# A change to a kernel

A Trainium2 kernel in Tile. Each change is traced through the code before it is run; then its result is given, and at the end why.

## The inputs

From the reference program:

~~~python
D_MODEL = 1024
BATCH = 1
SEQ = 128
DEPTH = 2
DEC_BATCH = 1
DEC_SEQ = 1024
PAST_LEN = 128
GRID_W = 64
N_EVEN = (DEPTH + 1) // 2
N_ODD = DEPTH // 2
EPS = 1e-6
H_A = 4
DH_A = D_MODEL // 8
W_A = H_A * DH_A
CHUNK_A = 128
FORGET_BIAS = 3.0
HQ_B = 8
HKV_B = 2
G_B = HQ_B // HKV_B
DH_B = D_MODEL // 16
W_B = HQ_B * DH_B
QBLOCK = 128
ROPE_THETA = 10000.0
H_C = 16
DH_C = D_MODEL // 16
W_C = H_C * DH_C
WIN_R_MAX = 8
WIN_C = 16
EVEN_SIZES = (W_A, W_A, W_A, W_A, 4 * H_A, W_B, HKV_B * DH_B, HKV_B * DH_B, W_A + W_B)
IN_EVEN = 4 * W_A + 4 * H_A + W_B + 2 * HKV_B * DH_B + W_A + W_B
IN_ODD = 4 * W_C
kernel_name = 'hybrid_mlstm_gqa_natten_diffusion_step'
_drawn_inputs = setup_inputs
def setup_inputs(seed: int = 0) -> dict:
    key = jax.random.key(seed)
    ks = jax.random.split(key, 32)
    nrm = lambda k, shape, s=1.0: s * jax.random.normal(k, shape, jnp.float32)
    gate_offset = jnp.tile(jnp.repeat(jnp.array([0.0, FORGET_BIAS], jnp.float32), H_A), 2)
    return {
        'x_prompt': nrm(ks[0], (BATCH, SEQ, D_MODEL)),
        'x_sample': nrm(ks[1], (DEC_BATCH, DEC_SEQ, D_MODEL)),
        'state_mlstm_C': nrm(ks[2], (DEC_BATCH, N_EVEN, 2, H_A, DH_A, DH_A), 0.1),
        'state_mlstm_n': nrm(ks[3], (DEC_BATCH, N_EVEN, 2, H_A, DH_A), 0.1),
        'state_mlstm_m': nrm(ks[4], (DEC_BATCH, N_EVEN, 2, H_A)),
        'cache_gqa_k': nrm(ks[5], (DEC_BATCH, N_EVEN, HKV_B, PAST_LEN, DH_B)),
        'cache_gqa_v': nrm(ks[6], (DEC_BATCH, N_EVEN, HKV_B, PAST_LEN, DH_B)),
        'cache_na_k': nrm(ks[7], (DEC_BATCH, N_ODD, H_C, PAST_LEN, DH_C)),
        'cache_na_v': nrm(ks[8], (DEC_BATCH, N_ODD, H_C, PAST_LEN, DH_C)),
        'c': nrm(ks[9], (DEC_BATCH, D_MODEL)),
        'c_ctx': nrm(ks[10], (D_MODEL,)),
        'w_mod': nrm(ks[11], (DEPTH, D_MODEL, 3 * D_MODEL), 0.5 * D_MODEL ** -0.5),
        'b_mod': nrm(ks[12], (DEPTH, 3 * D_MODEL), 0.01),
        'g_pre': 1.0 + nrm(ks[13], (DEPTH, D_MODEL), 0.05),
        'g_post': 1.0 + nrm(ks[14], (DEPTH, D_MODEL), 0.05),
        'w_in_ab': nrm(ks[15], (N_EVEN, D_MODEL, IN_EVEN), D_MODEL ** -0.5),
        'b_gates_ab': gate_offset + nrm(ks[16], (N_EVEN, 4 * H_A), 0.1),
        'g_hnorm_a': 1.0 + nrm(ks[17], (N_EVEN, W_A), 0.05),
        'g_qnorm_b': 1.0 + nrm(ks[18], (N_EVEN, DH_B), 0.05),
        'g_knorm_b': 1.0 + nrm(ks[19], (N_EVEN, DH_B), 0.05),
        'w_out_ab': nrm(ks[20], (N_EVEN, W_A + W_B, D_MODEL), (W_A + W_B) ** -0.5),
        'w_in_c': nrm(ks[21], (N_ODD, D_MODEL, IN_ODD), D_MODEL ** -0.5),
        'rpb_c': nrm(ks[22], (N_ODD, H_C, 2 * WIN_R_MAX - 1, 2 * WIN_C - 1), 0.1),
        'w_out_c': nrm(ks[23], (N_ODD, W_C, D_MODEL), W_C ** -0.5),
    }
def setup_inputs(seed=0):
    import zlib
    import numpy as np
    out = dict(_drawn_inputs(seed))
    spreads = {}
    factors = {'state_mlstm_C': 5.92,
     'state_mlstm_n': 21.922,
     'state_mlstm_m': 6.874,
     'cache_gqa_k': 8.0,
     'cache_gqa_v': 6.962,
     'g_post': 2.746,
     'g_hnorm_a': 4.561,
     'g_qnorm_b': 8.0,
     'rpb_c': 4.813}
    for name, (base, spread) in spreads.items():
        noise = np.random.default_rng([zlib.crc32(name.encode()), seed]).standard_normal(out[name].shape)
        drawn = base * np.exp(spread * noise) if base else spread * noise
        out[name] = __import__('jax').numpy.asarray(drawn.astype(out[name].dtype))
    for name, factor in factors.items():
        out[name] = (out[name] * factor).astype(out[name].dtype)
    return out
~~~

## The kernel

This version passes the check below. Parts that the changes do not touch are left out, as marked.

~~~python
from contextlib import ExitStack, contextmanager
import numpy as np
import concourse.bass as bass
import concourse.tile as tile
from concourse import mybir
from concourse._compat import with_exitstack
F32 = mybir.dt.float32
F32R = mybir.dt.float32r
AF = mybir.ActivationFunctionType
ALU = mybir.AluOpType
AX = mybir.AxisListType
PSUM = bass.MemoryType.PSUM
DRAM = bass.MemoryType.DRAM
P = 128
D = 1024
KB = D // P
T = 1152
NT = 9
NC = 3
CW = 384
HA = 4
DHB = 64
EPS = 1e-6
NEG = -1e30
NSLOT = 34
BANKS = {"pj": 2, "s": 3, "tr": 1, "ptr": 1, "o": 1}
TOKG = ((2576, 256, "kv"), (2064, 256, "q0"), (2320, 256, "q1"))
def chunk_order(d):
    return list(range(8)) if d == 0 else list(range(7, -1, -1))
class Kern:
    def __init__(self, ctx, tc, a, dbg):
        self.tc, self.nc, self.a, self.dbg = tc, tc.nc, a, dbg
        mk = lambda n, **k: ctx.enter_context(tc.tile_pool(name=n, bufs=1, **k))
        self.cp = mk("const")
        self.up = mk("slots")
        self.wp = mk("stage")
        self.sp = mk("small")
        self.dp = mk("scratch", space=DRAM)
        self.pp = mk("psum", space=PSUM)
        self.uid = 0
        self.flip = 0
        self.turn = self.turn5 = 0
    @contextmanager
    def phase(self, n, *tags):
        with self.tc.tile_pool(name=self.name(n), bufs=1, reuse_waits="tile") as tp:
            self.tp = tp
            for t in tags:
                self.t(*t)
            yield
    def name(self, n):
        self.uid += 1
        return f"{n}_{self.uid}"
    def u(self, shape, dt=F32, n="u"):
        return self.up.tile(shape, dt, tag="u", bufs=NSLOT, name=self.name(n))
    def ytile(self):
        return self.up.tile([P, T], F32, tag="y", bufs=1, name=self.name("y"))
    def st(self, shape, dt=F32, n="st"):
        return self.wp.tile(shape, dt, tag="st", bufs=3, name=self.name(n))
    def t(self, tag, bufs, shape, dt=F32):
        return self.tp.tile(shape, dt, tag=tag, bufs=bufs, name=self.name(tag))
    def sm(self, w, n="sm"):
        return self.sp.tile([P, w], F32, tag=f"sm{(w + 15) // 16}", bufs=16, name=self.name(n))
    def const(self, shape, n, dt=F32):
        return self.cp.tile(shape, dt, tag=n, name=n)
    def ps(self, tag, dt=F32):
        return self.pp.tile([P, 512], dt, tag=tag, bufs=BANKS[tag], name=self.name(tag))
    def evac(self, out, in_):
        self.flip ^= 1
        if self.flip:
            self.nc.scalar.copy(out, in_)
        else:
            self.nc.vector.tensor_copy(out, in_)
    def flipped(self, out, in_):
        self.nc.tensor.transpose(out, in_, self.ident)
    def split(self, hi, lo, src, eng_hi=None, eng_lo=None):
        nc = self.nc
        if eng_hi is nc.vector:
            nc.vector.tensor_copy(hi, src)
        else:
            nc.scalar.copy(hi, src)
        (eng_lo or nc.gpsimd).tensor_tensor(lo, src, hi.bitcast(F32), ALU.subtract)
    def weights(self, src, vec=False):
        nc = self.nc
        raw = self.wp.tile([P, D], F32, tag="raw", bufs=2, name=self.name("raw"))
        nc.sync.dma_start(raw, src)
        hi = self.u([P, D], F32R, "whi")
        lo = self.u([P, D], F32R, "wlo")
        self.split(hi, lo, raw, eng_lo=nc.vector if vec else None)
        return hi, lo
    def rstd(self, out, ss, n):
        nc = self.nc
        w = ss.shape[-1]
        nc.gpsimd.tensor_scalar(out, ss, 1.0 / n, EPS, ALU.mult, ALU.add)
        nc.gpsimd.tensor_tensor(out, out, self.mhalf[:, :w], ALU.pow)
    def setup(self):
# ... lines 96 to 107 left out
        pt = self.ps("tr")
# ... lines 109 to 120 left out
        self.csd = self.dp.tile([2 * KB, P], F32, name="csd")
        nc.vector.tensor_scalar(sl, sl, 0.5, None, ALU.mult)
        pt = self.ps("tr")
# ... lines 124 to 127 left out
        self.x1d = self.dp.tile([T, D], F32, name="x1d")
        self.ggd = self.dp.tile([2, KB, 2, P], F32, name="ggd")
        self.rbd = self.dp.tile([2, NT, 8, P], F32, name="rbd")
        self.yd = self.dp.tile([8, P, T], F32, name="yd")
        self.gzd = self.dp.tile([4, P, T], F32, name="gzd")
    def mod_group(self, g):
        nc, a = self.nc, self.a
        pm = self.ps("pj")
        for q in range(4):
            wm = self.u([P, 2, 512], n="wm")
# ... lines 138 to 145 left out
    def mod_first(self, kind):
        nc = self.nc
        m = self.const([P, KB, 2], f"mod0{kind}")
        for g in range(2):
            acc = self.mod_group(2 * kind + g)
            p2 = self.ps("tr")
            for j in range(4):
                nc.tensor.matmul(p2[:, 2 * j : 2 * j + 2], acc[:, j * P : (j + 1) * P], self.sel, start=True, stop=True)
            nc.vector.tensor_copy(m[:, 4 * g : 4 * g + 4, :], p2[:, 0:8].rearrange("p (b r) -> p b r", r=2))
        self.mod_end(m, 0, kind)
        return m
    def mod_end(self, m, l, kind):
# ... lines 158 to 162 left out
        if kind == 2:
            nc.vector.tensor_tensor(m, m, col(84 + 8 * l), ALU.mult)
            pt = self.ps("ptr")
            nc.tensor.transpose(pt[:16, :P], m.rearrange("p k r -> p (k r)"), self.ident)
            rows = self.st([16, P], n="gr")
            nc.vector.tensor_copy(rows, pt[:16, :P])
            nc.sync.dma_start(self.ggd[l].rearrange("k r p -> (k r) p"), rows)
    def mods_rest(self):
# ... lines 171 to 173 left out
        for hf in range(2):
            cb = self.t("cb", 1, [P, 2, 512])
            nc.sync.dma_start(cb.rearrange("p r (k f) -> p r k f", f=P), self.csd.rearrange("(o r k) f -> o r k f", o=1, r=2)[:, :, 4 * hf : 4 * hf + 4, :].to_broadcast([P, 2, 4, P]))
            for q in range(16):
                w = self.wp.tile([P, 2, 512], F32, tag="raw", bufs=2, name=self.name("wm"))
                nc.sync.dma_start(w.rearrange("p b k -> p (b k)"), a["w_modT"][hf, q])
                for b in range(2):
                    for r in range(2):
                        nc.vector.tensor_tensor_reduce(junk, w[:, b, :], cb[:, r, :], 1.0, 0.0, ALU.mult, ALU.add, mp[:, hf, q // 4, 2 * (q % 4) + b, r : r + 1])
                yield
        for j, (l, kind) in enumerate(((0, 2), (1, 0), (1, 1), (1, 2))):
            m = self.const([P, KB, 2], f"mod{l}{kind}")
            nc.vector.tensor_tensor(m, mp[:, 0, j], mp[:, 1, j], ALU.add)
# ... lines 187 to 189 left out
    def chunk(self, n):
        return [(self.u([P, 3, CW], F32R, n + "h"), self.u([P, 3, CW], F32R, n + "l")) for _ in range(3)]
    def norm_in(self, xt, tmp, xn):
        nc = self.nc
        ss = self.sm(1)
        nc.scalar.activation(tmp, xt, AF.Square, accum_out=ss)
        rs = self.sm(1)
        self.rstd(rs, ss, D)
        nc.vector.tensor_scalar(xn, xt, rs, None, ALU.mult)
    def norm_out(self, l, h, i, xn, full):
        nc = self.nc
        r = 0 if i < 8 else 1
        sh, sc = self.shift[l], self.scale[l]
        for g in range(2):
            pt = self.ps(("tr", "ptr")[g])
            for j in range(4):
                k = 4 * g + j
                self.flipped(pt[:, j * P : (j + 1) * P], xn[:, k * P : (k + 1) * P])
            for j in range(4):
                k = 4 * g + j
                o, s1, s2 = pt[:, j * P : (j + 1) * P], sc[:, k, r : r + 1], sh[:, k, r : r + 1]
                if j % 2:
                    nc.scalar.activation(full[:, k, :], o, AF.Identity, scale=s1, bias=s2)
                else:
                    nc.vector.tensor_scalar(full[:, k, :], o, s1, s2, ALU.mult, ALU.add)
        o = (i % 3) * P
        for kt, (hh, hl) in enumerate(h[i // 3]):
            n = 3 if kt < 2 else 2
            f = full[:, 3 * kt : 3 * kt + n, :]
            self.split(hh[:, :n, o : o + P], hl[:, :n, o : o + P], f, eng_lo=(nc.gpsimd, nc.vector, nc.vector)[kt])
    def act(self, h, k, c, lo=0, hi=CW):
        hh, hl = h[c][k // 3]
        return hh[:, k % 3, lo:hi], hl[:, k % 3, lo:hi]
    def feat(self, h, w, evac, chunks=range(NC)):
        nc = self.nc
        whi, wlo = w
        for c in chunks:
            ps = self.ps("pj")
            for k in range(KB):
                hh, hl = self.act(h, k, c)
                a, b = whi[:, k * P : (k + 1) * P], wlo[:, k * P : (k + 1) * P]
                nc.tensor.matmul(ps[:, :CW], a, hh, start=k == 0, stop=False)
                nc.tensor.matmul(ps[:, :CW], a, hl, start=False, stop=False)
                nc.tensor.matmul(ps[:, :CW], b, hh, start=False, stop=k == KB - 1)
            evac(c, ps[:, :CW])
    def tok(self, h, i, rhs, width):
        nc = self.nc
        ps = self.ps("pj")
        c, o = i // 3, (i % 3) * P
        for k in range(KB):
            hh, hl = self.act(h, k, c, o, o + P)
            a, b = rhs(k)
            nc.tensor.matmul(ps[:, :width], hh, a, start=k == 0, stop=False)
            nc.tensor.matmul(ps[:, :width], hh, b, start=False, stop=False)
            nc.tensor.matmul(ps[:, :width], hl, a, start=False, stop=k == KB - 1)
        return ps[:, :width]
    def silu_gate(self, out, ps):
        nc = self.nc
        th = self.st([P, CW], n="th")
        nc.scalar.activation(th, ps, AF.Tanh, scale=0.5)
        nc.gpsimd.tensor_scalar(th, th, 0.5, 0.5, ALU.mult, ALU.add)
        nc.vector.tensor_tensor(out, th, ps, ALU.mult)
    def gates_proj(self, h):
        nc, a = self.nc, self.a
        raw = self.st([P, KB, 16], n="graw")
        nc.sync.dma_start(raw.rearrange("p a b -> p (a b)"), a["w_gate"])
        wg = self.u([P, KB, 64], F32R, "wg")
        nc.vector.memset(wg.bitcast(F32), 0.0)
        self.split(wg[:, :, 0:16], wg[:, :, 32:48], raw)
        gT = self.u([16, T], n="gT")
        def run(c):
            ps = self.ps("pj")
            for k in range(KB):
                hh, hl = self.act(h, k, c)
                nc.tensor.matmul(ps[:64, :CW], wg[:, k, :], hh, start=k == 0, stop=False)
                nc.tensor.matmul(ps[:64, :CW], wg[:, k, :], hl, start=False, stop=k == KB - 1)
            cross = self.st([16, CW], n="cross")
            nc.scalar.copy(cross, ps[32:48, :CW])
            for o, x, y in self.rows(gT, c, ps[0:16, :CW], cross):
                nc.vector.tensor_tensor(o, x, y, ALU.add)
        return gT, run
    def gates(self, gT):
# ... lines 272 to 276 left out
        line = self.t("line", 1, [1, 5, 72])
# ... lines 278 to 281 left out
        pt = self.ps("tr")
        for i in range(NT):
            nc.tensor.transpose(pt[:, i * 16 : (i + 1) * 16], gT[:, i * P : (i + 1) * P], self.ident[:16, :16])
        gt = tk[:, 0:144].rearrange("p (a b) -> p a b", b=16)
        nc.vector.tensor_copy(gt.rearrange("p a b -> p (a b)"), pt[:, : NT * 16])
        pr = self.ps("tr")
        nc.tensor.matmul(pr[:, : NT * 16], self.rev, gt.rearrange("p a b -> p (a b)"), start=True, stop=True)
        prv = pr[:, : NT * 16].rearrange("p (a b) -> p a b", b=16)
        rows = []
        asm = tk[:, 144:288].rearrange("p (q a b) -> p q a b", q=2, b=8)
# ... lines 292 to 295 left out
        for kind in range(2):
            pt = self.ps("tr")
            nc.tensor.transpose(pt[:72, :P], asm[:, kind].rearrange("p a b -> p (a b)"), self.ident)
            r = next(g72)
            nc.vector.tensor_scalar(r, pt[:72, :P], bg[:72, kind : kind + 1], None, ALU.add)
            rows.append(r)
        li, fg = rows
        lf = next(g72)
        nc.vector.scalar_tensor_tensor(lf, fg, -1.0, fg, ALU.mult, ALU.min)
        nc.scalar.activation(lf, lf, AF.Exp)
        nc.scalar.activation(lf, lf, AF.Ln, bias=1.0)
        nc.vector.scalar_tensor_tensor(lf, fg, 0.0, lf, ALU.min, ALU.subtract)
        cst = next(g72)
        b = next(g72)
        nc.vector.memset(cst, 1.0)
        nc.vector.tensor_tensor_scan(b, cst, lf, 0.0, ALU.mult, ALU.add)
        A, WK, F, M, W = (q5[:, j, :] for j in range(5))
# ... lines 313 to 319 left out
        pc = self.ps("tr")
# ... lines 321 to 326 left out
        for s, order in dirs:
            nc.vector.tensor_copy(minn[:, order[0], s], m0[:, s])
        for i in range(NT):
            for s, order in dirs:
                c = order[i] if i < 8 else 8
                if i != 7:
                    nc.vector.tensor_tensor(mout[:, c, s], minn[:, c, s], amax[:, c, s], ALU.max)
            for s, order in dirs:
                c = order[i] if i < 8 else 8
                if i != 7:
                    o = minn[:, order[i + 1], s] if i < 7 else mout[:, c, s]
                    nc.vector.tensor_tensor(o, mout[:, c, s], bl[:, c, s], ALU.add)
        nc.sync.dma_start(a["out_m"], mout[:, 8, :])
# ... lines 340 to 346 left out
        pa = self.ps("tr")
        nc.tensor.matmul(pa[:, :72], one, ast, start=True, stop=True)
        nc.tensor.matmul(pa[:72, 72:73], v1(minn), one[:, 0:1], start=True, stop=True)
        self.ast = self.const([P, NT, 8], "astb")
        nc.vector.tensor_copy(self.ast.rearrange("p a b -> p (a b)"), pa[:, :72])
        mi = self.sm(2)
# ... lines 353 to 360 left out
        pt = self.ps("tr")
        for j in range(5):
            nc.tensor.transpose(pt[:, j * 72 : (j + 1) * 72], q5[:, j, :], self.ident[:72, :72])
        self.nat = self.const([P, 5, NT, 8], "nat")
        nv = self.nat.rearrange("p q c r -> p (q c) r")
        bw = tk[:, 288:468].rearrange("p (a r) -> p a r", r=4)
        ptv = pt[:, :360].rearrange("p (a r) -> p a r", r=8)
        nc.vector.tensor_copy(nv[:, :, 0:4], ptv[:, :, 0:4])
        nc.vector.tensor_copy(bw, ptv[:, :, 4:8])
        pr = self.ps("tr")
        nc.tensor.matmul(pr[:, :180], self.rev, bw.rearrange("p a b -> p (a b)"), start=True, stop=True)
        nc.vector.tensor_copy(nv[:, :, 4:8], pr[:, :180].rearrange("p (a r) -> p a r", r=4))
        pt = self.ps("tr")
        for j in range(2):
# ... lines 375 to 379 left out
    def states(self):
        nc, a = self.nc, self.a
        n0 = self.t("n0", 1, [8, P])
        nc.sync.dma_start(n0, a["n0"])
        pt = self.ps("tr")
        nc.tensor.transpose(pt[:, :8], n0, self.ident[:8, :8])
        self.n0T = self.const([P, 8], "n0T")
        nc.vector.tensor_copy(self.n0T, pt[:, :8])
    def by_cols(self, t):
        return t.rearrange("p (j r c) -> p j r c", r=16, c=8)
    def by_rows(self, t):
        return t.rearrange("p (r j c) -> p r j c", j=8, c=8)
    def rows(self, out, c, *ins):
        n = 3 if c < 2 else 2
        o = out[:, : 8 * P].rearrange("p (r j c) -> p j r c", j=8, c=8)[:, 3 * c : 3 * c + n]
        yield (o, *(self.by_cols(x[:, : n * P]) for x in ins))
        if c == 2:
            yield (out[:, 8 * P :], *(x[:, 2 * P :] for x in ins))
    def cols(self, t, ch):
        if ch == 8:
            return t[:, 8 * P :]
        return t[:, : 8 * P].rearrange("p (j r c) -> p r j c", j=8, r=16)[:, 2 * ch : 2 * ch + 2]
    def mlstm_proj(self, hd):
        nc = self.nc
        qT = self.u([P, T], n="qT")
        kT = self.u([P, T], n="kT")
        k = self.u([P, NT, P], n="k")
        vT = self.u([P, T], n="vT")
        v = self.u([P, NT, P + 1], n="v")
        gt = self.u([P, T], n="gate")
        def tok3(src, dst):
            for g in range(NC):
                pt = self.ps("ptr")
                for i in range(3):
                    s = (3 * g + i) * P
                    self.flipped(pt[:, i * P : (i + 1) * P], src[:, s : s + P])
                self.evac(dst[:, 3 * g : 3 * g + 3, 0:P], pt[:, :CW].rearrange("p (a b) -> p a b", b=P))
        def qev(c, ps):
            for o, x in self.rows(qT, c, ps):
                self.evac(o, x)
        def kev(c, ps):
            for o, x in self.rows(kT, c, ps):
                nc.scalar.activation(o, x, AF.Copy, scale=float(P) ** -0.5)
            if c == 2:
                tok3(kT, k)
        def vev(c, ps):
            for o, x in self.rows(vT, c, ps):
                self.evac(o, x)
            if c == 2:
                nc.vector.memset(v[:, :, P], 1.0)
                tok3(vT, v)
        def oev(c, ps):
            g = gt[:, c * CW : (c + 1) * CW]
            nc.scalar.activation(g, ps, AF.Tanh, scale=0.5)
            nc.gpsimd.tensor_scalar(g, g, 1.0, self.ghn[:, hd : hd + 1], ALU.add, ALU.mult)
        def zev(c, ps):
            z = self.st([P, CW], n="z")
            self.silu_gate(z, ps)
            g = gt[:, c * CW : (c + 1) * CW]
            nc.vector.tensor_tensor(g, g, z, ALU.mult)
        return (qT, kT, k, v, gt), (qev, kev, vev, oev, zev)
    def mlstm(self, hd, qT, kT, k, v, gt):
# ... lines 442 to 448 left out
        pt = self.ps("tr")
# ... lines 450 to 454 left out
        def update(chs):
            kw = self.t("kw", 2, [P, 2, P])
            for d in range(2):
                nc.gpsimd.tensor_tensor(kw[:, d, :], k[:, chs[d], :], nat[:, 1, chs[d], 4 * d + hd : 4 * d + hd + 1].to_broadcast([P, P]), ALU.mult)
            pu = self.ps("o")
            for d in range(2):
                nc.tensor.matmul(pu[:, d * P1 : (d + 1) * P1], kw[:, d, :], v[:, chs[d], :], start=True, stop=True)
            return [pu[:, d * P1 : (d + 1) * P1] for d in range(2)]
# ... lines 463 to 467 left out
        y = self.ytile()
        for g in range(NC):
            e = self.t("e", 3, [P, 2, CW])
            wb = self.t("e", 3, [P, 2, CW])
# ... lines 472 to 475 left out
            for d in range(2):
                ev = e[:, d, :].rearrange("p (c l) -> p c l", l=P)
                av = nat[:, 0, 3 * g : 3 * g + 3, 4 * d + hd, None].to_broadcast([P, 3, P])
                nc.gpsimd.tensor_tensor(ev, av, ev, ALU.subtract)
                s = 1 if d == 0 else -1
                nc.gpsimd.affine_select(out=ev, in_=ev, pattern=[[0, 3], [s, P]], compare_op=ALU.is_ge, fill=NEG, base=0, channel_multiplier=-s)
            ef = e.rearrange("p d l -> p (d l)")
# ... lines 483 to 518 left out
            pt = self.ps("tr")
# ... lines 520 to 534 left out
            pt = self.ps("tr")
# ... lines 536 to 539 left out
    def gqa_tables(self):
        nc, a = self.nc, self.a
        self.rope = self.t("rope", 1, [P, 2, NT, DHB])
        nc.sync.dma_start(self.rope.rearrange("p a b c -> p (a b c)"), a["rope"])
        self.gqk = self.t("gqk", 1, [P, 2, DHB])
        for j, nm in enumerate(("g_qn", "g_kn")):
            nc.sync.dma_start(self.gqk[:, j, :], a[nm].to_broadcast([P, DHB]))
        nc.vector.tensor_scalar(self.gqk[:, 0, :], self.gqk[:, 0, :], 0.125, None, ALU.mult)
# ... lines 548 to 567 left out
    def gqa_weights(self, g):
        a = self.a
        return [self.weights(a["w_tok"][g, :, q * D : (q + 1) * D], True) for q in range(2)]
    def key_stack(self, k, cols, bufs):
        nc = self.nc
        kd = self.t("kd", bufs, [P, 2, 2, 2, DHB], F32R)
        hi = kd[:, :, 0, 0, :]
        nc.scalar.copy(hi, k)
        nc.gpsimd.tensor_tensor(kd[:, :, 1, 0, :], k, hi.bitcast(F32), ALU.subtract)
        for part in range(2):
            nc.vector.tensor_copy(kd[:, :, part, 1, :], kd[:, :, part, 0, :].bitcast(F32))
        pt = self.ps("ptr", F32R)
        for j in range(2):
            for part in range(2):
                o = (2 * j + part) * P
                nc.tensor.transpose(pt[:, o : o + P], kd[:, j, part].rearrange("p a b -> p (a b)"), self.identr)
        cols(pt.bitcast(F32))
    def gqa_kv(self, h):
# ... lines 586 to 588 left out
        self.Kst = [self.u([P, T], F32R, n="Kst") for _ in range(4)]
        self.KstP = self.const([P, 4, P], "KstP", F32R)
        self.V = self.u([P, NT, P], n="V")
        self.VP = self.const([P, P], "VP")
        nc.sync.dma_start(self.V[:, 8, :].rearrange("p (h d) -> p h d", d=DHB), a["gv"].rearrange("h t d -> t h d"))
        for i in range(NT + 1):
            if i == NT:
                k = self.t("kc", 1, [P, 2, DHB])
                nc.sync.dma_start(k, a["gk"].rearrange("h t d -> t h d"))
            else:
                ps = self.tok(h, i, rhs, 256)
                k = self.norm_rope(ps[:, :P], 2, 1, i)
                nc.scalar.copy(self.V[:, i, :] if i < 8 else self.VP, ps[:, P:])
            if i == 8:
                nc.sync.dma_start(a["out_gk"].rearrange("h t d -> t h d"), k)
                nc.sync.dma_start(a["out_gv"].rearrange("h t d -> t h d"), self.VP.rearrange("p (h d) -> p h d", d=DHB))
            def put(pt):
                if i == 8:
                    self.evac(self.KstP.rearrange("p a b -> p (a b)"), pt)
                else:
                    s = (8 if i == NT else i) * P
                    for j in range(4):
                        self.evac(self.Kst[j][:, s : s + P], pt[:, j * P : (j + 1) * P])
            self.key_stack(k, put, 3)
    def gqa_q(self, h, g):
        nc = self.nc
        w = self.gqa_weights(1 + g)
        rhs = lambda k: tuple(x[:, (k % 4) * 256 : (k % 4 + 1) * 256] for x in w[k // 4])
        Q = []
        for i in range(NT):
            ps = self.tok(h, i, rhs, 256)
            q = self.norm_rope(ps, 4, 0, i)
            qs = self.t("kd", 3, [P, 4, 2, DHB], F32R)
            nc.scalar.copy(qs[:, :, 0, :], q)
            nc.vector.tensor_tensor(qs[:, :, 1, :], q, qs[:, :, 0, :].bitcast(F32), ALU.subtract)
            pt = self.ps(("tr", "ptr")[i % 2], F32R)
            for j in range(4):
                nc.tensor.transpose(pt[:, j * P : (j + 1) * P], qs[:, j].rearrange("p a b -> p (a b)"), self.identr)
            if i % 2 == 0:
                Q.append(self.u([P, 2, 4, P], F32R, n="Q"))
            self.evac(Q[-1][:, i % 2].rearrange("p a b -> p (a b)"), pt.bitcast(F32))
        return Q
    def zb(self, h):
        nc, a = self.nc, self.a
        for j in range(4):
            gz = self.u([P, T], n="gz")
            self.feat(h, self.weights(a["w_ab"][20 + j], True), lambda c, ps: self.silu_gate(gz[:, c * CW : (c + 1) * CW], ps))
            nc.sync.dma_start(self.gzd[j], gz)
    def gqa_unit(self, Q, K, V, po):
        nc = self.nc
        prs = []
        zero = self.zero[:, 0:1].to_broadcast([P, CW])
        for hh in range(2):
            pr = self.u([P, NC, CW], n="pr")
            m3 = self.sm(3)
            for c in range(NC):
                s = self.ps(("s", "s", "pj", "s", "pj")[self.turn5 % 5])
                self.turn5 += 1
                for part in range(2):
                    nc.tensor.matmul(s[:, :CW], Q[hh], K[part][:, c * CW : (c + 1) * CW], start=part == 0, stop=part == 1)
                nc.vector.tensor_tensor_reduce(pr[:, c, :], s[:, :CW], zero, -1.0, -NEG, ALU.add, ALU.min, m3[:, c : c + 1])
            nm = self.sm(1)
            nc.vector.tensor_reduce(nm, m3[:, :3], AX.X, ALU.min)
            r = self.sm(1)
            nc.scalar.activation(pr, pr, AF.Exp, bias=nm, scale=-1.0, accum_out=r)
            nc.vector.reciprocal(r, r)
            for c in range(NC):
                nc.gpsimd.tensor_scalar(pr[:, c, :], pr[:, c, :], r, 1.0, ALU.mult, ALU.mult)
            prs.append(pr)
        for c in range(NC):
            pts = []
            for hh in range(2):
                tr = self.ps(("tr", "ptr")[hh])
                for m in range(3):
                    self.flipped(tr[:, m * P : (m + 1) * P], prs[hh][:, c, m * P : (m + 1) * P])
                pt = self.t("pt", 6, [P, CW])
                if c == 1:
                    nc.vector.tensor_copy(pt, tr[:, :CW])
                else:
                    nc.scalar.copy(pt, tr[:, :CW])
                pts.append(pt)
            for m in range(3):
                kt = 3 * c + m
                for hh in range(2):
                    b = hh * DHB
                    nc.tensor.matmul(po[b : b + DHB, :], V[:, kt, :], pts[hh][:, m * P : (m + 1) * P], start=kt == 0, stop=kt == NT - 1, tile_position=(0, b))
    def gqa_pair(self, Q, j, between):
        nc = self.nc
        kv = j // 2
        K = self.Kst[2 * kv : 2 * kv + 2]
        V = lambda t: t[..., kv * DHB : (kv + 1) * DHB]
        gz = self.u([P, T], n="gz")
        nc.sync.dma_start(gz, self.gzd[j])
        y = self.ytile()
        for c in range(NC):
            po = self.ps("o")
            for t in range(3):
                i = 3 * c + t
                q = [Q[kv][i // 2][:, i % 2, 2 * (j % 2) + hh, :] for hh in range(2)]
                o = po[:, t * P : (t + 1) * P]
                if i < 8:
                    self.gqa_unit(q, K, V(self.V), o)
                    next(between, None)
                else:
                    self.ctx_unit(q, [[self.KstP[:, 2 * kv + part, :] for part in range(2)]] * 2, [V(self.VP)] * 2, o, ("pt", 6, [P, CW]))
            self.put_y(4 + j, c, po, gz, y)
        return y
    def put_y(self, k, c, po, gz, y):
        nc = self.nc
        o = slice(c * CW, (c + 1) * CW)
        nc.vector.tensor_tensor(y[:, o], po[:, :CW], gz[:, o], ALU.mult)
        if k < KB - 1:
            nc.sync.dma_start(self.yd[k, :, o], y[:, o])
    def ctx_unit(self, Q, K, V, po, tmp):
        nc = self.nc
        pr = self.t(*tmp)[:, : 2 * P].rearrange("p (h k) -> p h k", h=2)
        s = self.ps("s")[:, : 2 * P].rearrange("p (h k) -> p h k", h=2)
        for hh in range(2):
            for part in range(2):
                nc.tensor.matmul(s[:, hh, :], Q[hh], K[hh][part], start=part == 0, stop=part == 1)
        nm = self.sm(2)
        nc.vector.reduce_max(nm[:, :2], s, axis=AX.X, negate=True)
        r = self.sm(2)
        for hh in range(2):
            nc.scalar.activation(pr[:, hh, :], s[:, hh, :], AF.Exp, bias=nm[:, hh : hh + 1], accum_out=r[:, hh : hh + 1])
        nc.vector.reciprocal(r[:, :2], r[:, :2])
        nc.gpsimd.tensor_tensor(pr, pr, r[:, :2, None].to_broadcast([P, 2, P]), ALU.mult)
        tr = self.ps("tr")
        for hh in range(2):
            self.flipped(tr[:, hh * P : (hh + 1) * P], pr[:, hh, :])
        pt = self.t(*tmp)[:, : 2 * P]
        self.evac(pt, tr[:, : 2 * P])
        for hh in range(2):
            b = hh * DHB
            nc.tensor.matmul(po[b : b + DHB, :], V[hh], pt[:, hh * P : (hh + 1) * P], start=True, stop=True, tile_position=(0, b))
    def load_y(self, c, last):
        nc = self.nc
        ch = self.chunk("y")
        for k in range(KB):
            if k < KB - 1:
                y = self.st([P, CW], n="yl")
                nc.sync.dma_start(y, self.yd[k, :, c * CW : (c + 1) * CW])
            else:
                y = last[:, c * CW : (c + 1) * CW]
            hh, hl = ch[k // 3]
            self.split(hh[:, k % 3], hl[:, k % 3], y, eng_lo=(nc.gpsimd, nc.vector)[k % 2])
        return ch
    def out_proj(self, yh, w, i, xt, o, out_ap):
        nc = self.nc
        ss = self.sm(2)
        for n in range(2):
            ps = self.tok(yh, i, lambda k: tuple(x[:, n * 512 : (n + 1) * 512] for x in w[k]), 512)
            oh = o[:, n * 512 : (n + 1) * 512]
            nc.scalar.activation(oh, ps, AF.Square, accum_out=ss[:, n : n + 1])
            nc.vector.tensor_copy(oh, ps)
        rs = self.sm(1)
        nc.vector.tensor_tensor(rs, ss[:, 0:1], ss[:, 1:2], ALU.add)
        self.rstd(rs, rs, D)
        nc.vector.scalar_tensor_tensor(o, o, rs, self.gg, ALU.mult, ALU.mult)
        nc.gpsimd.tensor_tensor(xt, xt, o, ALU.add)
        nc.sync.dma_start(out_ap, xt)
    def load_gg(self, l, r, gg):
        nc = self.nc
        self.gg = gg
        nc.sync.dma_start(self.gg, self.ggd[l : l + 1, :, r, :].to_broadcast([P, KB, P]))
        self.gg = self.gg.rearrange("p k f -> p (k f)")
    def na_proj(self, h, p):
        nc, a = self.nc, self.a
        W = lambda b: self.weights(a["w_c"][4 * p + b])
        two = lambda t: t[2 * p : 2 * p + 2].rearrange("h t d -> t h d")
        v2 = lambda t: t.rearrange("p (h d) -> p h d", d=DHB)
        vc = self.t("vc", 2, [P, P])
        nc.sync.dma_start(v2(vc), two(a["nv"]))
        kc = self.st([P, 2, DHB], n="kc")
        nc.sync.dma_start(kc, two(a["nk"]))
        kx = self.t("kx", 2, [P, 4, P], F32R)
        self.key_stack(kc, lambda pt: self.evac(kx.rearrange("p a b -> p (a b)"), pt), 1)
        gz = self.u([P, T], n="gz")
        self.feat(h, W(3), lambda c, ps: self.silu_gate(gz[:, c * CW : (c + 1) * CW], ps))
        v = self.u([P, NT, P], n="v")
        def vev(c, ps):
            vT = self.st([P, CW], n="vT")
            self.evac(vT, ps)
            pt = self.ps("ptr")
            for i in range(3):
                self.flipped(pt[:, i * P : (i + 1) * P], vT[:, i * P : (i + 1) * P])
            nc.vector.tensor_copy(v[:, 3 * c : 3 * c + 3, :].rearrange("p a b -> p (a b)"), pt[:, :CW])
        self.feat(h, W(2), vev)
        nc.sync.dma_start(two(a["out_nv"]), v2(v[:, 8, :]))
        q = [self.u([P, T], F32R, n="q") for _ in range(2)]
        def qev(c, ps):
            o = slice(c * CW, (c + 1) * CW)
            for hh in range(2):
                b = hh * DHB
                hi, lo = q[hh][b : b + DHB, o], q[hh][DHB - b : 2 * DHB - b, o]
                nc.scalar.activation(hi, ps[b : b + DHB], AF.Copy, scale=0.125)
                nc.vector.scalar_tensor_tensor(lo, ps[b : b + DHB], 0.125, hi.bitcast(F32), ALU.mult, ALU.subtract)
        self.feat(h, W(0), qev)
        k = [[self.u([P, T], F32R, n="k") for _ in range(2)] for _ in range(2)]
        kp = self.st([P, P], n="kp")
        def kev(c, ps):
            o = slice(c * CW, (c + 1) * CW)
            for hh in range(2):
                b = slice(hh * DHB, hh * DHB + DHB)
                r = slice(DHB - hh * DHB, 2 * DHB - hh * DHB)
                hi, lo = k[hh][0], k[hh][1]
                nc.scalar.copy(hi[b, o], ps[b])
                nc.vector.tensor_tensor(lo[b, o], ps[b], hi[b, o].bitcast(F32), ALU.subtract)
                for part in range(2):
                    nc.sync.dma_start(k[hh][part][r, o].bitcast(F32), k[hh][part][b, o].bitcast(F32))
            if c == 2:
                nc.vector.tensor_copy(kp, ps[:, 256:])
                tr = self.ps("ptr")
                self.flipped(tr[:, :P], kp)
                ko = self.st([P, P], n="ko")
                nc.vector.tensor_copy(ko, tr[:, :P])
                nc.sync.dma_start(two(a["out_nk"]), v2(ko))
        self.feat(h, W(1), kev)
        return q, k, v, gz, kx, vc
    def na_pair(self, p, q, k, v, gz, kx, vc):
        nc, a = self.nc, self.a
        bias = []
        for hh in range(2):
            b = self.u([P, T], n="bias")
            nc.sync.dma_start(b, a["na_bias"][2 * p + hh])
            bias.append(b)
        y = self.ytile()
        for c in range(NC):
            po = self.ps("o")
            for t in range(3):
                j = 3 * c + t
                o = po[:, t * P : (t + 1) * P]
                if j < 8:
                    self.na_unit(q, k, v, kx, vc, bias, j, o, p == 7)
                else:
                    cut = lambda t: t[:, 8 * P :]
                    self.ctx_unit([cut(q[hh]) for hh in range(2)], [[cut(k[hh][part]) for part in range(2)] for hh in range(2)], [v[:, 8, 0:DHB], v[:, 8, DHB:]], o, ("pt", 4, [P, 512]))
            self.put_y(p, c, po, gz, y)
        return y
    def na_unit(self, q, k, v, kx, vc, bias, j, po, alone):
        nc = self.nc
        j0, j1 = max(j - 1, 0), min(j + 1, 7)
        nl = (j1 - j0 + 1) * P
        n = nl + P
        lo, co, bo = (0, nl, 0) if j == 0 else (P, 0, 256 if j < 7 else 768)
        pts = []
        for hh in range(2):
            qs = q[hh][:, j * P : (j + 1) * P]
            s = self.ps("s" if not alone else ("s", "s", "pj", "s", "pj")[(2 * j + hh) % 5])
            for part in range(2):
                nc.tensor.matmul(s[:, lo : lo + nl], qs, k[hh][part][:, j0 * P : (j1 + 1) * P], start=part == 0, stop=part == 1)
            for part in range(2):
                nc.tensor.matmul(s[:, co : co + P], qs, kx[:, 2 * hh + part, :], start=part == 0, stop=part == 1)
            x = self.t("sb", 3, [P, 512])[:, :n]
            nm = self.sm(1)
            nc.vector.tensor_tensor_reduce(x, s[:, :n], bias[hh][:, bo : bo + n], -1.0, -NEG, ALU.add, ALU.min, nm)
            r = self.sm(1)
            nc.scalar.activation(x, x, AF.Exp, bias=nm, scale=-1.0, accum_out=r)
            nc.vector.reciprocal(r, r)
            nc.gpsimd.tensor_scalar(x, x, r, 1.0, ALU.mult, ALU.mult)
            tr = self.ps("ptr" if alone and hh else "tr")
            for i in range(n // P):
                self.flipped(tr[:, i * P : (i + 1) * P], x[:, i * P : (i + 1) * P])
            pt = self.t("pt", 4, [P, 512])
            self.evac(pt[:, :n], tr[:, :n])
            pts.append(pt)
        nk = n // P
        for i in range(nk):
            for hh in range(2):
                b = hh * DHB
                vs = vc[:, b : b + DHB] if i * P == co else v[:, j0 + i - lo // P, b : b + DHB]
                nc.tensor.matmul(po[b : b + DHB, :], vs, pts[hh][:, i * P : (i + 1) * P], start=i == 0, stop=i == nk - 1, tile_position=(0, b))
    def run(self):
        nc, a = self.nc, self.a
        x = lambda i: a["x_sample"][i * P : (i + 1) * P, :] if i < 8 else a["x_prompt"]
        W = lambda hd, b: self.weights(a["w_ab"][5 * hd + b])
        with self.phase("front"):
            self.setup()
            xs = []
            def load(i):
                xt = self.u([P, D], n="x")
                nc.sync.dma_start(xt, x(i))
                self.norm_in(xt, self.t("x", 5, [P, D]), xt)
                xs.append(xt)
            def norm(i):
                self.norm_out(0, h, i, xs[i], self.t("x", 5, [P, KB, P]))
            for i in range(3):
                load(i)
            for kind in range(2):
                (self.shift, self.scale)[kind][0] = self.mod_first(kind)
            for i in range(3, NT):
                load(i)
            self.ghn = self.const([P, 4], "ghn")
            nc.vector.tensor_scalar(self.ghn, self.par[:, 80:84], 0.5, None, ALU.mult)
            h = [self.chunk("h") for _ in range(NC)]
            for i in range(3):
                norm(i)
            gT, grun = self.gates_proj(h)
            pr, evs = self.mlstm_proj(0)
            w = [W(0, b) for b in range(3)]
            for c in range(NC):
                for b in range(4):
                    if b == 0:
                        grun(c)
                    else:
                        self.feat(h, w[b - 1], evs[b - 1], [c])
                    if b < 3 and c < 2:
                        norm(3 * c + 3 + b)
        rest = iter(())
        def blocks(hd, evs, bs):
            for b in bs:
                w = W(hd, b)
                for c in range(NC):
                    self.feat(h, w, evs[b], [c])
                    next(rest, None)
# ... lines 904 to 909 left out
        with self.phase("mlstm", ("c0", 1, [P, 2, P]), ("e", 3, [P, 2, CW])):
            rest = self.mods_rest()
            for hd in range(HA):
                self.mlstm(hd, *pr)
                if hd < HA - 1:
                    pr = nxt
                    blocks(hd + 1, evs, (2, 3, 4))
                    if hd < HA - 2:
                        nxt, evs = self.mlstm_proj(hd + 2)
                        blocks(hd + 2, evs, (0, 1))
            for _ in rest:
                pass
        with self.phase("g", ("nr", 3, [P, 4, 256]), ("kd", 3, [P, 2, 2, 2, DHB], F32R)):
            self.gqa_tables()
            self.zb(h)
            self.gqa_kv(h)
            Q = [self.gqa_q(h, g) for g in range(2)]
        w, between = [], iter(())
        with self.phase("gqa"):
            for j in range(4):
                if j == 2:
                    between = (w.append(self.weights(a["w_out"][0, k], k % 2)) for k in range(KB))
                last = self.gqa_pair(Q, j, between)
        h = []
        with self.phase("out0"):
            yh = [self.load_y(0, last)]
            for c in range(NC):
                if c < 2:
                    yh.append(self.load_y(c + 1, last))
                h.append(self.chunk("h"))
                for i in range(3 * c, 3 * c + 3):
                    if i in (0, 8):
                        self.load_gg(0, i // 8, self.t("gg", 1, [P, KB, P]))
                    xt = self.t("x", 4, [P, D])
                    nc.sync.dma_start(xt, x(i))
                    o = self.t("x", 4, [P, D])
                    self.out_proj(yh, w, i, xt, o, self.x1d[i * P : (i + 1) * P, :])
                    self.norm_in(xt, o, o)
                    self.norm_out(1, h, i, o, self.t("x", 4, [P, KB, P]))
        with self.phase("na"):
            for p in range(8):
                pr = self.na_proj(h, p)
                last = self.na_pair(p, *pr)
            w = [self.weights(a["w_out"][1, k], k % 2) for k in range(KB)]
        yh = [self.load_y(0, last)]
        for c in range(NC):
            if c < 2:
                yh.append(self.load_y(c + 1, last))
            for i in range(3 * c, 3 * c + 3):
                if i in (0, 8):
                    self.load_gg(1, i // 8, self.u([P, KB, P], n="gg"))
                xt = self.u([P, D], n="x")
                nc.sync.dma_start(xt, self.x1d[i * P : (i + 1) * P, :])
                self.out_proj(yh, w, i, xt, self.u([P, D], n="o"), a["out_ys"][i * P : (i + 1) * P, :] if i < 8 else a["out_yp"])
@with_exitstack
def tile_kernel(ctx: ExitStack, tc: tile.TileContext, dbg=None, **a):
    Kern(ctx, tc, a, dbg).run()
def _by_cols(t):
    return np.ascontiguousarray(t.reshape(16, 8, 8, -1).transpose(1, 0, 2, 3)).reshape(t.shape)
def _by_rows(t):
    return np.ascontiguousarray(t.reshape(8, 16, 8, -1).transpose(1, 0, 2, 3)).reshape(t.shape)
def _rope_tables():
    f32 = np.float32
    t = _by_cols(np.arange(1024))
    row, col = (t // 64).astype(f32), (t % 64).astype(f32)
    q = DHB // 4
    freqs = (f32(10000.0) ** (-np.arange(q, dtype=f32) / f32(q))).astype(f32)
    ar, ac = row[:, None] * freqs, col[:, None] * freqs
    cos = np.concatenate([np.cos(ar), np.cos(ar), np.cos(ac), np.cos(ac)], 1)
    sin = np.concatenate([-np.sin(ar), np.sin(ar), -np.sin(ac), np.sin(ac)], 1)
    cos = np.concatenate([cos, np.ones((P, DHB))], 0)
    sin = np.concatenate([sin, np.zeros((P, DHB))], 0)
    tab = np.stack([cos, sin]).astype(f32).reshape(2, NT, P, DHB)
    return np.ascontiguousarray(tab.transpose(2, 0, 1, 3).reshape(P, 2 * NT * DHB))
def _consts():
    c = np.zeros((P, 258), np.float32)
    c[:, :P] = np.eye(P)
    c[:, P : 2 * P] = np.eye(P)[::-1]
    for p in range(P):
        if p % 32 < 2:
            c[p, 2 * P + p % 32] = 1.0
    return c
def _bias_index():
    WR, WC, R, G = 8, 16, 16, 64
    def part(j, j0, j1):
        q = np.arange(P)
        qr, qc = q // 8, 8 * j + q % 8
        kk = np.arange((j1 - j0 + 1) * P)
        kr, kc = (kk % P) // 8, 8 * (j0 + kk // P) + kk % 8
        rs = np.clip(qr - WR // 2, 0, R - WR)[:, None]
        cs = np.clip(qc - WC // 2, 0, G - WC)[:, None]
        ok = (kr >= rs) & (kr < rs + WR) & (kc >= cs) & (kc < cs + WC)
        ix = (kr[None] - qr[:, None] + WR - 1) * (2 * WC - 1) + kc[None] - qc[:, None] + WC - 1
        return np.where(ok, ix, -1)
    zero = np.full((P, P), -2)
    return np.concatenate([part(0, 0, 1), zero, part(3, 2, 4), zero, part(7, 6, 7)], 1)
def _blocks(w, cols, width=P):
    return np.stack([w[:, c : c + width].reshape(KB, P, width).transpose(1, 0, 2).reshape(P, KB * width) for c in cols])
def layout(i):
# ... lines 1009 to 1020 left out
    a["b_gates"] = np.tile(g["b_gates_ab"].reshape(2, 2, 4).transpose(0, 2, 1).reshape(8, 2), (NT, 1))
# ... lines 1022 to 1029 left out
    a["w_tok"] = _blocks(w, [c for c, _, _ in TOKG], 256)
    a["w_out"] = np.stack([g["w_out_ab"][0], g["w_out_c"][0]]).reshape(2, KB, P, D)
    a["w_c"] = _blocks(g["w_in_c"][0], [b * D + p * P for p in range(8) for b in range(4)])
    ix = _bias_index()
# ... lines 1034 to 1038 left out
OUTS = {
# ... lines 1040 to 1049 left out
SHAPES = [(1, P, D), (1, 1024, D), (1, 1, 2, 4, P, P), (1, 1, 2, 4, P), (1, 1, 2, 4), (1, 1, 2, P, DHB), (1, 1, 2, P, DHB), (1, 1, 16, P, DHB), (1, 1, 16, P, DHB)]
def finish(o):
    o = [np.asarray(x) for x in o]
    o[1] = _by_rows(o[1])
    return tuple(x.reshape(s) for x, s in zip(o, SHAPES))
def kernel(**inputs):
# ... lines 1056 to 1059 left out
    for n, v in layout(inputs).items():
        arrays[f"in_{n}_dram"] = v
        args[n] = nc.dram_tensor(f"in_{n}_dram", v.shape, F32, kind="ExternalInput").ap()
    for i, (n, shape) in enumerate(OUTS.items()):
        args[n] = nc.dram_tensor(f"out_{i}_dram", shape, F32, kind="ExternalOutput").ap()
    with tile.TileContext(nc, schedule_with_timeline_sim=True) as tc:
        tile_kernel(tc, **args)
    r = _run(nc, [arrays], core_ids=[0])
    return finish([r.results[0][f"out_{i}_dram"] for i in range(len(OUTS))])
~~~

## The check

Each version is built for the chip and then run in the instruction-level simulator with its race detector on. The run must end, and the outputs must be finite and agree with the reference within bounds. A version can fail by a data race, a semaphore race, a deadlock, NaN or inf, wrong values, a read of memory that it has not written, or a refusal by the build. The simulator fills memory that was never written with NaN and refuses most reads of bytes that still belong to an earlier tile. Tile gives a tile its slot at its first write; tiles of one tag take their slots in the order in which the code first writes them, while other ready work may be reordered; a deadlock over slots is found when the kernel is built. The race detector takes semaphore waits and drains, with what follows from them, as order. Queue order serves between TensorE's matmuls and transposes, except in the row-tile case below; on another engine it does not order a compute instruction's write after an earlier compute instruction's read, whatever the distance. It also counts as data races, when nothing orders them, two engines on one PSUM bank and 32-partition quadrant, reads included; two matmuls from different row tiles of one tiling mode into one bank and quadrant; and two Pool instructions in which different Q7 cores both read or both write the same 16 partitions, the cores being counted from each operand's start partition. A wait on an engine's compute instruction covers its earlier compute instructions. Most reads of SBUF or PSUM bytes last written under another tensor's name are refused, padding included.

## Change 1, to the kernel above

~~~diff
--- before.py
+++ after.py
@@ -639,10 +639,10 @@
         prs = []
         zero = self.zero[:, 0:1].to_broadcast([P, CW])
         for hh in range(2):
-            pr = self.u([P, NC, CW], n="pr")
+            pr = self.t("pr", 4, [P, NC, CW])
             m3 = self.sm(3)
             for c in range(NC):
-                s = self.ps(("s", "s", "pj", "s", "pj")[self.turn5 % 5])
+                s = self.ps(['s', 's', 's'][self.turn5 % 3])
                 self.turn5 += 1
                 for part in range(2):
                     nc.tensor.matmul(s[:, :CW], Q[hh], K[part][:, c * CW : (c + 1) * CW], start=part == 0, stop=part == 1)
@@ -658,11 +658,12 @@
         for c in range(NC):
             pts = []
             for hh in range(2):
-                tr = self.ps(("tr", "ptr")[hh])
+                self.turn = self.turn + 1
+                tr = self.ps(['tr', 'pj', 'ptr', 'pj'][self.turn % 4])
                 for m in range(3):
                     self.flipped(tr[:, m * P : (m + 1) * P], prs[hh][:, c, m * P : (m + 1) * P])
-                pt = self.t("pt", 6, [P, CW])
-                if c == 1:
+                pt = self.t("pt", 4, [P, CW])
+                if (c + hh) % 2:
                     nc.vector.tensor_copy(pt, tr[:, :CW])
                 else:
                     nc.scalar.copy(pt, tr[:, :CW])
@@ -690,7 +691,7 @@
                     self.gqa_unit(q, K, V(self.V), o)
                     next(between, None)
                 else:
-                    self.ctx_unit(q, [[self.KstP[:, 2 * kv + part, :] for part in range(2)]] * 2, [V(self.VP)] * 2, o, ("pt", 6, [P, CW]))
+                    self.ctx_unit(q, [[self.KstP[:, 2 * kv + part, :] for part in range(2)]] * 2, [V(self.VP)] * 2, o, ("pt", 4, [P, CW]))
             self.put_y(4 + j, c, po, gz, y)
         return y
     def put_y(self, k, c, po, gz, y):
@@ -816,6 +817,8 @@
         for c in range(NC):
             po = self.ps("o")
             for t in range(3):
+                if t:
+                    yield
                 j = 3 * c + t
                 o = po[:, t * P : (t + 1) * P]
                 if j < 8:
@@ -824,7 +827,7 @@
                     cut = lambda t: t[:, 8 * P :]
                     self.ctx_unit([cut(q[hh]) for hh in range(2)], [[cut(k[hh][part]) for part in range(2)] for hh in range(2)], [v[:, 8, 0:DHB], v[:, 8, DHB:]], o, ("pt", 4, [P, 512]))
             self.put_y(p, c, po, gz, y)
-        return y
+            yield y
     def na_unit(self, q, k, v, kx, vc, bias, j, po, alone):
         nc = self.nc
         j0, j1 = max(j - 1, 0), min(j + 1, 7)
@@ -834,7 +837,7 @@
         pts = []
         for hh in range(2):
             qs = q[hh][:, j * P : (j + 1) * P]
-            s = self.ps("s" if not alone else ("s", "s", "pj", "s", "pj")[(2 * j + hh) % 5])
+            s = self.ps("s")
             for part in range(2):
                 nc.tensor.matmul(s[:, lo : lo + nl], qs, k[hh][part][:, j0 * P : (j1 + 1) * P], start=part == 0, stop=part == 1)
             for part in range(2):
@@ -948,19 +951,26 @@
                     self.norm_out(1, h, i, o, self.t("x", 4, [P, KB, P]))
         with self.phase("na"):
             for p in range(8):
-                pr = self.na_proj(h, p)
-                last = self.na_pair(p, *pr)
-            w = [self.weights(a["w_out"][1, k], k % 2) for k in range(KB)]
-        yh = [self.load_y(0, last)]
-        for c in range(NC):
-            if c < 2:
-                yh.append(self.load_y(c + 1, last))
-            for i in range(3 * c, 3 * c + 3):
+                unit = self.na_pair(p, *self.na_proj(h, p))
+                if p < 7:
+                    for _ in unit:
+                        pass
+            w, yh = [], []
+            def out(i):
                 if i in (0, 8):
                     self.load_gg(1, i // 8, self.u([P, KB, P], n="gg"))
                 xt = self.u([P, D], n="x")
                 nc.sync.dma_start(xt, self.x1d[i * P : (i + 1) * P, :])
                 self.out_proj(yh, w, i, xt, self.u([P, D], n="o"), a["out_ys"][i * P : (i + 1) * P, :] if i < 8 else a["out_yp"])
+            for j, last in enumerate(unit):
+                for k in range(3 * j, min(3 * j + 3, KB)):
+                    w.append(self.weights(a["w_out"][1, k], k % 2))
+                if j % 3 == 2:
+                    yh.append(self.load_y(j // 3, last))
+                if j > 3:
+                    out(j - 4)
+            for i in range(5, NT):
+                out(i)
 @with_exitstack
 def tile_kernel(ctx: ExitStack, tc: tile.TileContext, dbg=None, **a):
     Kern(ctx, tc, a, dbg).run()
~~~

### Trace

1. Hunks in order.
- `gqa_unit`: `pr` moves from the `u` tag (34 slots) to tag `pr`, 4 bufs, [128,3,384] fp32, in the `gqa` phase pool.
- Score tile `s`: PSUM tag `s` only (3 banks).
- `tr`: rotates over `tr`, `pj`, `ptr`, `pj` through `self.turn`.
- `pt`: 6 to 4 bufs; the copy engine follows `(c + hh) % 2`.
- `ctx_unit` call in `gqa_pair`: `("pt", 4, [P, CW])`.
- `na_pair` becomes a generator: bare `yield` before t=1 and t=2, `yield y` after `put_y`.
- `na_unit`: `s` always on tag `s`.
- `run`: for p=7 the `w_out` weights, `load_y` and `out(i)` are interleaved with the units, inside phase `na`. Touches tags `u`, `raw`, `st`, `y`, `pj`, DRAM `yd`, `x1d`, `ggd`.

2. `pr` and `pt` in phase `gqa`. `pr` is 3·384·4 = 4608 B per partition, 18432 B for 4; `pt` is 4·1536 = 6144 B. The phase total goes from 9216 to 24576 B. Does it fit? Phase `g` holds `nr` at 3·4096 = 12288, `kd` at 3·2048 = 6144, `rope` at 4608, `gqk` at 512 and `kc` at 512, which is 24064 B before the left-out lines. Phases `front` (`x`, 5·4096 = 20480) and `out0` (16384 + 4096) are lower. The new pool is 512 B above the printed part of `g`. Printed fixed pools, as far as the printed lines show: `u` 34·4608 = 156672, `y` 4608, `st` at least 4608, `raw` 8192, sum at least 174080; with 24576 that is at least 198656 of about 212992, leaving at most about 14 KiB for constants and `sm`. The constants of `setup` are left out, so the total cannot be formed.
Liveness: two `pr` per unit, both read by the transposes of that unit; two `pt` per c, read by the matmuls of the same c. `ctx_unit` needs two `pt`-tag tiles. Four slots cover each case.

3. PSUM rotation in `gqa`. Each `s` is released by its `tensor_tensor_reduce`, so three banks cycle without a cycle of waits. `self.turn` starts at 0: first unit gives pj, ptr (c=0), pj, tr (c=1), pj, ptr (c=2); the second unit starts at turn 7: pj, tr. The two `tr` tiles of one c always carry different tags, and each has a single reader, its copy. `gqa_pair` runs no projection, so `pj` is free there. Both VectorE and ScalarE read PSUM legally, and in `gqa_unit` never the same tile. Rotation closed.

4. The generator. Yields per c: None (after t=0), None (after t=1), y (after `put_y`). So j = 0..8, and `last` is `y` at j = 2, 5, 8, exactly where `j % 3 == 2` calls `load_y`. `load_y(c)` reads `last[:, c*CW:(c+1)*CW]`, written just before by `put_y(7, c, ...)`; `yd[0..6]` were written by pairs 0..6. Weights: j=0 k=0..2, j=1 k=3..5, j=2 k=6,7; j≥3 gives an empty range. For p<7 the generator is exhausted, so nothing is skipped.

5. `out(i)` indices. out(0) at j=4, out(1) at j=5, out(2) at j=6, out(3) at j=7, out(4) at j=8, then 5..8. `tok` uses `h[i // 3]`: out(0..2) need `yh[0]` (j=2), out(3), out(4) need `yh[1]` (j=5), out(6..8) need `yh[2]` (j=8). All exist, and all nine tiles are stored. `load_gg` at i=0 and i=8 is unchanged. The `o` bank stays open across yields, but `out_proj` uses only `pj`. `alone` still sends hh=1 to `ptr`, unused by `out_proj`.

6. Slots of tag `u` (34). Question: can the interleaved order hold more than 34 live tiles? Live when pair 7 starts: `gz` 1, `v` 1, `q` 2, `k` 4, `bias` 2 = 10. `h` (18 tiles) is released once the last `feat` of `na_proj(h, 7)` ends, which waits on nothing later. `weights` takes 2 tiles each, 16 for eight, all read by out(8). `load_y` takes `chunk`: 6 tiles.
In code order:
- j=0: 10 + 6 = 16.
- j=1: 22.
- j=2: 26 after the weights, then `yh[0]` gives 32.
- j=3: unit 3, no allocation.
- j=4: unit 4, then out(0) writes `gg` (33), `xt` (34), `o` (35).
`xt` and `o` are needed together: `nc.gpsimd.tensor_tensor(xt, xt, o, ALU.add)`. `gg` is read until out(7). `yh[0]` is read until out(2), and each `tok` reads k=0..7, so all six tiles.

7. Can anything free a slot before `o` of out(0) is written? The statement of the check allows ready work to be reordered, so later units may run ahead. Units 5, 6, 7 allocate no `u` tile; `bias` is last read in unit 7 (`j < 8`). Unit 5 writes bank `po` of c=1; `put_y` c=1 releases it; then c=2 runs units 6, 7, the `ctx_unit` and `put_y`, releasing all 10. This path must be tested against other tags.
- `sm`: all widths 1 to 16 share tag `sm1`, 16 bufs, first written in code order. out(0) allocates `ss = self.sm(2)`, first written by `activation(oh, ps, AF.Square, accum_out=ss[:, n:n+1])`, the same instruction that first writes `o`.
- Unit 5, coded after out(0), allocates `nm = self.sm(1)` under the same tag `sm1` ((1+15)//16 = (2+15)//16 = 1). Its first write must come after the first write of `ss`.
So unit 5's `tensor_tensor_reduce` waits for the Square, the Square waits for a `u` slot for `o`, and the slots wait on unit 5 onward.

8. The 34 holders at that point, each tested. `q`: unit 5 to 7 and `ctx_unit` read both. The score matmuls could run ahead only three `s` banks; unit 5 takes two, unit 6 hh=0 one, each released by a blocked reduce, so unit 7 and the `ctx_unit` reads of `q` and `k` remain. `v` is read by the matmuls of later units, `gz` by `put_y` c=1 and c=2, `bias` by the blocked reduces. `w` 16, `yh[0]` 6, `gg` 1, `xt` 1 all have readers at or after out(0). The sum 10 + 16 + 6 + 1 + 1 = 34 leaves no slot, and none can be released. The old order avoided this: `yh[0]`, `yh[1]`, `w`, `gg`, `xt`, `o` were 31, after pair 7's tiles were gone.

9. Weighing. The space for phase `gqa` grows by 15 KiB and cannot be summed fully; a refusal is possible but the printed sizes leave room. Indices, PSUM rotation and reads of `y` and `yd` close. The slot cycle at out(0), 35 `u` tiles needed with the `sm1` order blocking unit 5, holds on every schedule and is found at build. The forecast is a deadlock.

Verdict before the run: it deadlocks (chance of passing: 6 in 100).

### Result

The version deadlocked.

~~~text
DeadlockException: Deadlock detected!
Tile s_3221_16766 (needed by I-16767, InstMatmult from kernel.py::842) is waiting for a slot of tag 's' of pool 'psum' (bufs=3); all of that tag's slots are held by s_3183_16598, s_3189_16617, s_3215_16747.
Tile yl_3204_16663 (needed by I-16664, InstDMACopy from kernel.py::731) is waiting for a slot of tag 'st' of pool 'stage' (bufs=3); all of that tag's slots are held by yl_3201_16651, yl_3202_16655, yl_3203_16659.
Tile o_3178_16535 (needed by I-16562, InstActivation from kernel.py::743) is waiting for a slot of tag 'u' of pool 'slots' (bufs=34); all of that tag's slots are held by bias_3074_16213, bias_3075_16215, gg_3176_16531, gz_3030_15804, k_3061_16097, k_3062_16098, k_3063_16099, k_3064_16100, q_3053_16002, q_3054_16003, v_3040_15898, whi_3091_16263, whi_3094_16269, whi_3097_16275, whi_3112_16327, whi_3115_16333, whi_3118_16339, whi_3133_16392, whi_3136_16398, wlo_3092_16264, wlo_3095_16270, wlo_3098_16276, wlo_3113_16328, wlo_3116_16334, wlo_3119_16340, wlo_3134_16393, wlo_3137_16399, x_3177_16533 [cut]
Tile pj_3211_16685 (needed by I-16686, InstMatmult from kernel.py::242) is waiting for a slot of tag 'pj' of pool 'psum' (bufs=2); all of that tag's slots are held by pj_3180_16537, pj_3181_16564.
If the tiles on a line above must be live at the same time, raise bufs= for their tag or give some of them another tag.
  line 1075, in kernel: with tile.TileContext(nc, schedule_with_timeline_sim=True) as tc:
~~~

## Trying a fix

Steps 6 to 8 found it: `o_3178_16535`, `InstActivation` at line 743, is the 35th tile for the 34 slots of `u`; the list is cut. The `pj`, `s` and `st` lines follow. Counted in code order, `load_y(1)` at j=5 would then overfill `u` again.

~~~diff
--- before.py
+++ after.py
@@ -819,5 +819,5 @@
             for t in range(3):
                 if t:
-                    yield
+                    yield y
                 j = 3 * c + t
                 o = po[:, t * P : (t + 1) * P]
@@ -962,12 +962,13 @@
                 xt = self.u([P, D], n="x")
                 nc.sync.dma_start(xt, self.x1d[i * P : (i + 1) * P, :])
-                self.out_proj(yh, w, i, xt, self.u([P, D], n="o"), a["out_ys"][i * P : (i + 1) * P, :] if i < 8 else a["out_yp"])
+                o = self.wp.tile([P, D], F32, tag="raw", bufs=2, name=self.name("o"))
+                self.out_proj(yh, w, i, xt, o, a["out_ys"][i * P : (i + 1) * P, :] if i < 8 else a["out_yp"])
             for j, last in enumerate(unit):
                 for k in range(3 * j, min(3 * j + 3, KB)):
                     w.append(self.weights(a["w_out"][1, k], k % 2))
-                if j % 3 == 2:
-                    yh.append(self.load_y(j // 3, last))
                 if j > 3:
                     out(j - 4)
+                if j in (2, 6, 8):
+                    yh.append(self.load_y(len(yh), last))
             for i in range(5, NT):
                 out(i)
~~~

With `o` in `raw`, idle after the eight weights, out(0) needs 10 + 16 + 6 + `gg` + `xt` = 34. `load_y(1)` now follows out(2), the last reader of `yh[0]`, so out(3), coded after the last read of `bias`, needs 8 + 16 + 6 + `gg` + `xt` = 32; `load_y(2)` follows pair 7. Every slot then needs only releases coded earlier, and no pool grows. `yield y` supplies `last` at j=6. The risk is the zero margin in `u` and a fault elsewhere that the deadlock hid. Chance of passing: 86 in 100.

The patched version passed the check.

The pass confirms that the two moves together break the cycle: `o` into `raw`, and `load_y(1)` behind out(2). Neither move was run alone, and the patched version was not run on a chip. The fault is cured and the interleaving stays. It gives up loading `yh[1]` at j=5, and `o` alternates between two `raw` slots. Moving `xt` to `raw` instead would give out(0) the same count.

## Why change 1 failed

The stated Tile rule decides: tiles of one tag are first written in code order, so a blocked first write also holds back later tiles of its tag. The link through `sm1` is likely, since the message prints no `sm1` wait. Before the change, out(0) was coded after every reader of pair 7's tiles, so their slots could be released first.

On a chip. The build stops while the instructions are being ordered, so no program exists and nothing reaches a chip.

On a chip. The build stops while the instructions are being ordered, so no program exists and nothing reaches a chip.

The trace in hindsight. Steps 6 to 8 decided it. Step 8's count of 31 for the old order is right: 12 + 16 + 3. A number in step 2 is false: it sizes a `u` slot at 4608 B, but a tag's slots take the size of its largest tile, and `v = self.u([P, NT, P + 1], n="v")` is 9·129·4 = 4644 B. The tag therefore takes at least 34·4644 = 157896 B, not 156672 B, which leaves at most about 13 KiB rather than 14. This did not affect the verdict. Step 2's space doubt rested on the left-out `setup`; the patched version keeps that pool and was built, which settles it.

To carry over. When a change interleaves a later stage into a loop whose tiles stay live, count the live tiles of each shared tag at every new allocation in code order. Then check whether the work that would free a slot must wait for the blocked write, for example through a data dependence, through the first-write order of any tag or through a slot of another tag.
